# A change to a kernel

A Trainium2 kernel in raw Bass. Each change is traced through the code before it is run; then its result is given, and at the end why.

## The inputs

From the reference program:

~~~python
D_MODEL = 1024
BATCH = 1
SEQ = 256
DEPTH = 2
DEC_BATCH = 8
DEC_SEQ = 4
PAST_LEN = 2048
PAGE_SIZE = 128
MIX_WIDTH = D_MODEL
CONV_WIDTH = MIX_WIDTH // 2
CONV_K = 3
DN_HEADS = 4
DN_HEAD_DIM = (MIX_WIDTH - CONV_WIDTH) // DN_HEADS
DN_WIDTH = DN_HEADS * DN_HEAD_DIM
DN_CONV_K = 4
DN_CHUNK = 64
D_FF = 2816
N_EXPERTS = 8
TOP_K = 2
D_EXPERT = D_FF // 2
N_DENSE = (DEPTH + 1) // 2
N_MOE = DEPTH // 2
DEEPNORM_ALPHA = (2.0 * DEPTH) ** 0.25
DEEPNORM_BETA = (8.0 * DEPTH) ** -0.25
LN_EPS = 1e-5
RMS_EPS = 1e-6
OFF_CB = 0
OFF_CC = OFF_CB + CONV_WIDTH
OFF_CH = OFF_CC + CONV_WIDTH
OFF_QKV = OFF_CH + CONV_WIDTH
OFF_Z = OFF_QKV + 3 * DN_WIDTH
OFF_BETA = OFF_Z + DN_WIDTH
OFF_A = OFF_BETA + DN_HEADS
P_TOTAL = OFF_A + DN_HEADS
kernel_name = 'hymba_conv_gdn_deepnorm_adaln_step'
F32 = jnp.float32
_drawn_inputs = setup_inputs
def setup_inputs(seed: int = 0) -> dict:
    key = jax.random.key(seed)
    ks = jax.random.split(key, 32)
    nrm = jax.random.normal
    d = D_MODEL
    dt = jnp.exp(jax.random.uniform(ks[10], (DEPTH, DN_HEADS), F32, np.log(1e-3), np.log(1e-1)))
    return {
        'x_prompt': nrm(ks[0], (BATCH, SEQ, d), F32),
        'x_sample': nrm(ks[1], (DEC_BATCH, DEC_SEQ, d), F32),
        'state_conv': nrm(ks[2], (DEPTH, DEC_BATCH, CONV_K - 1, CONV_WIDTH), F32),
        'state_dn_conv': nrm(ks[3], (DEPTH, DEC_BATCH, DN_CONV_K - 1, 3 * DN_WIDTH), F32),
        'state_dn': 0.1 * nrm(ks[4], (DEPTH, DEC_BATCH, DN_HEADS, DN_HEAD_DIM, DN_HEAD_DIM), F32),
        'c_prompt': nrm(ks[5], (BATCH, d), F32),
        'c_sample': nrm(ks[6], (DEC_BATCH, d), F32),
        'w_in': nrm(ks[7], (DEPTH, d, P_TOTAL), F32) * d ** -0.5,
        'conv_w': nrm(ks[8], (DEPTH, CONV_K, CONV_WIDTH), F32) * CONV_K ** -0.5,
        'dn_conv_w': nrm(ks[9], (DEPTH, DN_CONV_K, 3 * DN_WIDTH), F32) * DN_CONV_K ** -0.5,
        'a_log': jnp.log(jax.random.uniform(ks[11], (DEPTH, DN_HEADS), F32, 1.0, 16.0)),
        'dt_bias': dt + jnp.log(-jnp.expm1(-dt)),
        'dn_norm_w': 1.0 + 0.02 * nrm(ks[12], (DEPTH, DN_HEAD_DIM), F32),
        'w_out': nrm(ks[13], (DEPTH, MIX_WIDTH, d), F32) * MIX_WIDTH ** -0.5 * DEEPNORM_BETA,
        'w_ada': nrm(ks[14], (DEPTH, d, 6 * d), F32) * d ** -0.5 * 0.2,
        'b_ada': 0.02 * nrm(ks[15], (DEPTH, 6 * d), F32),
        'ln_g': 1.0 + 0.02 * nrm(ks[16], (DEPTH, 2, d), F32),
        'ln_b': 0.02 * nrm(ks[17], (DEPTH, 2, d), F32),
        'w_ff_gate': nrm(ks[18], (N_DENSE, d, D_FF), F32) * d ** -0.5,
        'w_ff_up': nrm(ks[19], (N_DENSE, d, D_FF), F32) * d ** -0.5,
        'w_ff_down': nrm(ks[20], (N_DENSE, D_FF, d), F32) * D_FF ** -0.5 * DEEPNORM_BETA,
        'w_router': nrm(ks[21], (N_MOE, d, N_EXPERTS), F32) * d ** -0.5,
        'b_router': 0.01 * nrm(ks[22], (N_MOE, N_EXPERTS), F32),
        'w_exp_gate': nrm(ks[23], (N_MOE, N_EXPERTS, d, D_EXPERT), F32) * d ** -0.5,
        'w_exp_up': nrm(ks[24], (N_MOE, N_EXPERTS, d, D_EXPERT), F32) * d ** -0.5,
        'w_exp_down': nrm(ks[25], (N_MOE, N_EXPERTS, D_EXPERT, d), F32) * D_EXPERT ** -0.5 * DEEPNORM_BETA,
    }
def setup_inputs(seed=0):
    import zlib
    import numpy as np
    out = dict(_drawn_inputs(seed))
    spreads = {}
    factors = {'dn_norm_w': 7.359, 'b_router': 4.078}
    for name, (base, spread) in spreads.items():
        noise = np.random.default_rng([zlib.crc32(name.encode()), seed]).standard_normal(out[name].shape)
        drawn = base * np.exp(spread * noise) if base else spread * noise
        out[name] = jnp.asarray(drawn.astype(out[name].dtype))
    for name, factor in factors.items():
        out[name] = (out[name] * factor).astype(out[name].dtype)
    return out
~~~

## The kernel

This version passes the check below. Parts that the changes do not touch are left out, as marked.

~~~python
from contextlib import ExitStack
import concourse.bass as bass
from concourse import mybir
F32 = mybir.dt.float32
F32R = mybir.dt.float32r
ALU = mybir.AluOpType
ACT = mybir.ActivationFunctionType
AX_X = mybir.AxisListType.X
P = 128
D = 1024
KT = D // P
NP_ = 256
NSEQ = 8
NT = 4
NS = NSEQ * NT
N = NP_ + NS
DEPTH = 2
CW = 512
CT = CW // P
H = 4
QT = 3 * H
CK, DK = 3, 4
CE = NP_ + CK - 1 + NSEQ * (NT + CK - 1)
DE = NP_ + DK - 1 + NSEQ * (NT + DK - 1)
DS0 = NP_ + DK - 1
CS0 = NP_ + CK - 1
PTOT = 3592
FF = 2816
FT = FF // P
NE = 8
DX = FF // 2
XT = DX // P
QTR = KT // 2
ALPHA = (2.0 * DEPTH) ** 0.25
LN_EPS = 1e-5
RMS_EPS = 1e-6
NU = 9
DEC = 8
C1U = [1, 3, 5, 7, 8]
BLK = 2048
RAW = 6
SPLIT = 2
W_IN = [('k', 8), ('k', 9), ('q', 6), ('q', 7), ('v', 10), ('v', 11),
        ('z', 12), ('z', 13), ('c', 2), ('h', 4), ('c', 3), ('h', 5), ('b', 0), ('b', 1)]
ADA_CB = 6 * D // 512
LEVELS = [2, 4, 8, 16, 32, 64]
GRP = {'A': (2, 3, [0, 1, 2, 3]), 'B': (6, 7, [4, 5, 6, 7]), 'C': (2, 3, [8])}
XCB = -(-DX // 256)
XUP = 2 * XCB
XD_K = [6, XT - 6]
XDB = D // 256
XB = XUP + 2 * XDB
XRAW = 8
XSPLIT = 4
TT = 96
NTT = N // TT
DENSE = 2
CAPS = [min(N, 2 * N // (r + 1)) for r in range(NE)]
CAPS = [c + c % 2 for c in CAPS]
SLOTS = []
SLOT_OFF = {}
for _r in range(DENSE, NE):
    SLOT_OFF[_r] = sum(w_ for _, _, w_ in SLOTS)
    _parts = -(-CAPS[_r] // P)
    for _i in range(_parts):
        SLOTS.append((_r, SLOT_OFF[_r] + _i * (CAPS[_r] // _parts), CAPS[_r] // _parts))
NSLOT = sum(w_ for _, _, w_ in SLOTS)
TILES = {r: [i for i, t in enumerate(SLOTS) if t[0] == r] for r in range(DENSE, NE)}
WMAX = max(CAPS[DENSE:])
UG_CUT = (0, 336, NSLOT)
CHUNK = [4, 4, 3]
DOWN = [(0, 0), (0, 1), (1, 0), (1, 1), (0, 2), (1, 2)]
SUP = 4 * len(CHUNK)
SB = SUP + len(DOWN)
def x_blocks():
    out = []
    for r in range(NE):
        if r < DENSE:
            for b in range(XB):
                if b < XUP:
                    out.append((r, b, KT, min(256, DX - b // 2 * 256)))
                else:
                    out.append((r, b, XD_K[b % 2], 256))
        else:
            for b in range(SB):
                if b < SUP:
                    out.append((r, b, 4, CHUNK[b // 4] * P))
                else:
                    out.append((r, b, CHUNK[DOWN[b - SUP][1]], 512))
    return out
def chunks_of(n_):
    return sum(len(TILES[DENSE + x // len(CHUNK)]) for x in range(n_))
def halves_of(n_):
    return sum(len(TILES[DENSE + x // 2]) for x in range(n_))
XG = x_blocks()
NX = len(XG)
XFIRST = [next(g for g, t in enumerate(XG) if t[0] == r) for r in range(NE)]
def steps_of():
    s = [('start',), ('params',)]
    early = [(0, c) for c in range(ADA_CB)] + [(1, c) for c in range(4)]
    late = [(1, c) for c in range(4, ADA_CB)]
    ada = list(early)
    last = []
    def more_ada(n=1):
        for _ in range(n):
            if ada:
                a = ada.pop(0)
                if last:
                    s.append(('adaT', *last.pop()))
                s.append(('ada', *a))
                last.append(a)
    def flush():
        if last:
            s.append(('adaT', *last.pop()))
    def tile(l, m, t):
        s.append(('pt', l, m, t))
    for l in range(DEPTH):
        if l == 0:
            more_ada(4)
            flush()
        else:
            assert not ada
            ada += late
        fill = [(m, t) for m in range(6, 14) for t in range(2)]
        def filler(n=1):
            for _ in range(n):
                tile(l, *fill.pop(0))
        def cv(g, h):
            s.append(('cv', l, g, h))
        def solve(k, lev):
            s.append((k, l, lev, 'A'))
            s.append((k, l, lev, 'B'))
            if lev == 2:
                s.append((k, l, lev, 'C'))
        def one(*names):
            for name in names:
                s.append((name, l))
        one('st_in')
        s.append(('u', l, 0))
        if l > 0:
            more_ada(2)
        one('st_cp', 'ba')
        tile(l, 0, 0)
        one('ba2')
        tile(l, 0, 1)
        cv('k', 0)
        one('gb')
        tile(l, 1, 0)
        cv('k', 1)
        one('gc')
        tile(l, 1, 1)
        cv('k', 2)
        one('gs')
        cv('k', 3)
        tile(l, 2, 0)
        s.append(('ss', l, 'k'))
        tile(l, 2, 1)
        s.append(('norm', l, 'k'))
        one('gx')
        cv('q', 0)
        tile(l, 3, 0)
        one('kk')
        cv('q', 1)
        more_ada()
        tile(l, 3, 1)
        cv('q', 2)
        one('tokk')
        cv('q', 3)
        one('mt')
        tile(l, 4, 0)
        one('tm')
        s.append(('ss', l, 'q'))
        tile(l, 4, 1)
        solve('X', 2)
        cv('v', 0)
        s.append(('norm', l, 'q'))
        tile(l, 5, 0)
        solve('Y', 2)
        cv('v', 1)
        tile(l, 5, 1)
        solve('X', 4)
        one('gi')
        more_ada()
        solve('Y', 4)
        cv('v', 2)
        one('att', 'xs')
        cv('v', 3)
        filler()
        solve('X', 8)
        one('qd')
        filler()
        solve('Y', 8)
        s.append(('st_out', l, 0))
        if l == 0:
            more_ada()
        else:
            filler()
        solve('X', 16)
        s.append(('st_out', l, 1))
        filler()
        solve('Y', 16)
        s.append(('st_out', l, 2))
        one('sd_in')
        more_ada()
        solve('X', 32)
        one('v8')
        filler()
        solve('Y', 32)
        if l == 0:
            more_ada()
        else:
            filler()
        solve('X', 64)
        filler()
        solve('Y', 64)
        if l == 0:
            more_ada()
        filler()
        one('tokv')
        if l == 0:
            more_ada()
            filler(2)
        filler()
        one('wt')
        filler()
        one('c0')
        filler()
        one('c1')
        if l == 0:
            more_ada()
            filler()
        filler()
        one('c2')
        if l == 0:
            filler()
        filler()
        one('on')
        s.append(('su', l, 0))
        filler()
        one('og')
        s.append(('su', l, 1))
        filler(len(fill))
        one('cs_out')
        for m in range(4):
            for t in range(2):
                s.append(('wo', l, m, t))
            if m == 0:
                one('sd_out')
            if m == 1 or (l == 0 and m == 2):
                more_ada()
        s.append(('lnm', l, 0))
        more_ada()
        s.append(('lnv', l, 0))
        more_ada(1 if l == 0 else 99)
        flush()
        s.append(('u', l, 1))
        s.append(('ffn', l) if l % 2 == 0 else ('moe', l))
        s += [('lnm', l, 1), ('lnv', l, 1)]
    assert not ada and not last
    s.append(('out',))
    return s
STEPS = steps_of()
OUT_BANKS = (0, 1, 2, 3, 6, 7)
def banks_of(step):
    k = step[0]
    one = lambda *b: {x: 1 for x in b}
    if k == 'start':
        return one(*range(8))
    if k == 'params':
        return one(0, 1, 2)
    if k == 'ada':
        return one(4)
    if k == 'adaT':
        return one(5)
    if k in ('ba', 'ba2'):
        return one(7)
    if k == 'st_in':
        return one(6)
    if k in ('pt', 'wo'):
        return one(step[3])
    if k in ('ss', 'gc', 'on'):
        return one(2, 3, 6, 7)
    if k == 'st_out':
        return one(5)
    if k == 'cs_out':
        return one(6)
    if k == 'tokk':
        return one(2, 3, 6)
    if k == 'tokv':
        return one(7, 2, 3)
    if k == 'att':
        return one(6, 7, 2)
    if k == 'kk':
        return one(3, 6, 7)
    if k == 'mt':
        return one(2, 3, 6)
    if k == 'X':
        return one(GRP[step[3]][0])
    if k == 'Y':
        return one(*(GRP[step[3]][:2] if step[2] < 64 else GRP[step[3]][1:2]))
    if k == 'wt':
        return one(2, 3, 6)
    if k == 'c0':
        return one(7, 2, 3)
    if k == 'c1':
        return one(6, 3)
    if k == 'c2':
        return one(7, 2, 3)
    if k == 'su':
        return one(2, 3, 6, 7)
    if k == 'lnm':
        return one(6)
    if k == 'lnv':
        return one(7)
    if k == 'out':
        return one(*OUT_BANKS)
    return {}
def positions():
    n = m = a = 0
    out = []
    for s in STEPS:
        out.append((n, m, a))
        if s[0] == 'ada':
            n, a = n + 2, a + 2
        elif s[0] in ('pt', 'wo') and s[3] == 0:
            n = n + 1
        elif s[0] == 'ffn':
            n, m = n + FFN_BLOCKS, m + FFN_BLOCKS
    return out
UP_CB = FF // 256
UP_ROUNDS = UP_CB // 3
DOWN_K = [8, 8, 6]
FFN_BLOCKS = 2 * UP_CB + 12
POS = positions()
W_SLOT = {_s[:3]: _p[0] % RAW for _s, _p in zip(STEPS, POS) if _s[0] in ('pt', 'wo') and _s[3] == 0}
W_TURN = {_s[:3]: _p[0] // RAW for _s, _p in zip(STEPS, POS) if _s[0] in ('pt', 'wo') and _s[3] == 0}
SPLITS = []
for _s, (_n, _m, _a) in zip(STEPS, POS):
    if _s[0] == 'ffn':
        SPLITS += [(_n + _b, BLK) for _b in range(2 * UP_CB)]
        SPLITS += [(_n + 2 * UP_CB + _b, DOWN_K[_b % 3] * 256) for _b in range(12)]
F0 = next(p[1] for t, p in zip(STEPS, POS) if t[0] == 'ffn')
BY_DVE = [F0 <= x < F0 + FFN_BLOCKS for x in range(len(SPLITS))]
def lo_of(m):
    return ("lo_made_dve" if BY_DVE[m] else "lo_made"), BY_DVE[:m + 1].count(BY_DVE[m])
LOADS = []
_f = [0] * 8
for _s, (_n, _m, _a) in zip(STEPS, POS):
    if _s[0] == 'ada':
        LOADS += [('ada', _a), ('ada', _a + 1)]
    elif _s[0] in ('pt', 'wo') and _s[3] == 0:
        LOADS.append(('tile', _f[1] + 1))
    elif _s[0] == 'ffn':
        LOADS += [('lo', _m + _b) for _b in range(FFN_BLOCKS)]
    for _b, _k in banks_of(_s).items():
        _f[_b] += _k
def slot_freed(slot):
    kind, v = LOADS[max(x for x in range(len(LOADS)) if x % RAW == slot)]
    if kind == 'lo':
        return lo_of(v)
    return ("bank_full1", v) if kind == 'tile' else ("ada_used", v + 1)
M_END = FFN_BLOCKS
def rep(ap, at, n):
    a = ap.unsqueeze(at)
    shape = list(a.shape)
    shape[at] = n
    return a.broadcast_to(shape)
def program(nc, ins, outs, steps=None):
    steps = STEPS if steps is None else steps
    with ExitStack() as ctx:
        def sb(name, shape, dt=F32):
            return ctx.enter_context(nc.sbuf_tensor(name, shape, dt))
        sems = {}
        def S(name):
            if name not in sems:
                sems[name] = ctx.enter_context(nc.semaphore(name))
            return sems[name]
        bank = [ctx.enter_context(nc.psum_tensor(f"bank{i}", [P, 512], F32)) for i in range(8)]
        full = [S(f"bank_full{i}") for i in range(8)]
        read = [S(f"bank_read{i}") for i in range(8)]
        raw = sb("raw", [P, RAW, BLK])
        raw_at = nc.sbuf_base - 4 * RAW * BLK
        hi = [sb(f"hi{i}", [P, BLK], F32R) for i in range(SPLIT)]
        hi_at = nc.sbuf_base - 4 * SPLIT * BLK
        lo = [sb(f"lo{i}", [P, BLK], F32R) for i in range(SPLIT)]
        lo_at = nc.sbuf_base - 4 * SPLIT * BLK
        xT = sb("xT", [P, KT, N])
        UH = sb("UH", [P, KT, N], F32R)
        uh_at = nc.sbuf_base - 4 * KT * N
        um_at = nc.sbuf_base
        UL = sb("UL", [P, KT, N], F32R)
        UM = nc.alloc_sbuf_tensor_at("UM", [P, KT, N], F32, offset=um_at)
        ul_at = nc.sbuf_base - 4 * KT * N
        mod = sb("mod", [P, 2, 6 * KT, 1 + NSEQ])
        pT = sb("pT", [P, 3, P])
        ident = sb("ident", [P, P])
        ones = sb("ones", [P, P])
        tri = sb("tri", [P, P])
        eps = sb("eps", [P, 3])
        mask_at = (nc.sbuf_base + 63) // 64 * 64
        tri4 = sb("tri4", [P, P])
        blk4 = sb("blk4", [P, P])
        lows = sb("lows", [P, P])
        lows4 = sb("lows4", [P, P])
        lev = {s: sb(f"lev{s}", [P, P]) for s in [1] + LEVELS}
        lev1T = sb("lev1T", [P, P])
        sel = sb("sel", [P, 1 + NSEQ])
        mask8 = sb("mask8", [P, NSEQ])
        hm = sb("hm", [P, H])
        cT = sb("cT", [P, KT, 32])
        par = sb("par", [P, 2, 2, NU])
        wba = sb("wba", [P, 2, KT, 32])
        small = sb("small", [P, 256])
        adas = sb("adas", [P, 512])
        pb = sb("pb", [P, N + P])
        KV8 = sb("KV8", [P, 2, P])
        CSC = sb("CSC", [P, CT, 2 * (1 + NSEQ)])
        splits = sum(FFN_BLOCKS for x in steps if x[0] == 'ffn')
        base = nc.sbuf_base
        base = (base + 63) // 64 * 64
        limit = nc.sbuf_usable_end
        def at(name, off, shape, dt=F32):
            n = 1
            for x in shape[1:]:
                n *= x
            assert base + 4 * (off + n) <= limit, (name, base + 4 * (off + n) - limit)
            return nc.alloc_sbuf_tensor_at(name, shape, dt, offset=base + 4 * off)
        U = P * NU
        o = 0
        EXT_O = o; o += 4096
        QKV_O = o; o += QT * N
        CH_O = o; o += CT * CE
        Z_O = o; o += H * N
        T_O = o; o += U
        TT_O = o; o += U
        ATT_O = o; o += U
        KD_O = o; o += U
        VB_O = o; o += U
        R_O = o; o += 5 * P
        WT_O = o; o += 4 * P
        WQ_O = o; o += 2 * P
        QD_O = o; o += 4 * P
        SP_O = o; o += 4 * P
        CB_O = o; o += (4 * DE + 7) // 8 * 8
        EG_O = o; o += 5 * P
        CT_O = o; o += 2 * KT
        EXT = at("EXT", EXT_O, [P, QT, DE])
        SD = at("SD", EXT_O, [P, NSEQ, H, P])
        QKV = at("QKV", QKV_O, [P, QT, N])
        M = nc.alloc_sbuf_tensor_at("M", [P, NU, P], F32, offset=uh_at)
        MT = nc.alloc_sbuf_tensor_at("MT", [P, NU, P], F32, offset=uh_at + 4 * U)
        V = at("V", QKV_O + 2 * U, [P, NU, P])
        OT = at("OT", QKV_O, [P, H, N])
        RBO = at("RBO", QKV_O + U, [P, H, N])
        CH = at("CH", CH_O, [P, CT, CE])
        Z = at("Z", Z_O, [P, H, N])
        Tm = at("Tm", T_O, [P, NU, P])
        GS = nc.alloc_sbuf_tensor_at("GS", [P, NU, P], F32, offset=lo_at)
        TTm = at("TTm", TT_O, [P, NU, P])
        GI = nc.alloc_sbuf_tensor_at("GI", [P, NU, P], F32, offset=lo_at + 4 * BLK)
        U32 = at("U32", T_O, [P, KT, N])
        NST = nc.alloc_sbuf_tensor_at("NST", [3 * 9, QT * P], F32, offset=hi_at + 4 * BLK)
        NSC = at("NSC", T_O, [2 * 9, CT * P])
        ATT = at("ATT", ATT_O, [P, NU, P])
        RB = at("RB", ATT_O, [P, H, N])
        SIN = nc.alloc_sbuf_tensor_at("SIN", [3 * NSEQ, QT * P + CW], F32, offset=hi_at + 4 * BLK)
        SQQ = nc.alloc_sbuf_tensor_at("SQQ", [P, H, N], F32, offset=hi_at + 4 * BLK)
        KD = at("KD", KD_O, [P, NU, P])
        SQ = at("SQ", KD_O, [P, H, N])
        VB = at("VB", VB_O, [P, NU, P])
        GU = at("GU", VB_O, [P, NU, P])
        VX = at("VX", VB_O, [P, NSEQ, P])
        R = at("R", R_O, [P, 5, P])
        WT = at("WT", WT_O, [P, H, P])
        WQ = at("WQ", WQ_O, [P, 2, P])
        QD = at("QD", QD_O, [P, H, P])
        SP = at("SP", SP_O, [P, H, P])
        CB = at("CB", CB_O, [P, 4, DE])
        WM = nc.alloc_sbuf_tensor_at("WM", [P, H, NSEQ, 36], F32, offset=lo_at)
        QM = nc.alloc_sbuf_tensor_at("QM", [P, H, NSEQ, 36], F32, offset=lo_at + 4 * BLK)
        X = nc.alloc_sbuf_tensor_at("X", [P, NU, P], F32, offset=hi_at)
        SQO = at("SQO", CB_O, [P, H, N])
        EG = at("EG", EG_O, [P, 5, P])
        CTM = nc.alloc_sbuf_tensor_at("CTM", [P, 2, N], F32, offset=hi_at + 4 * U)
        YTM = nc.alloc_sbuf_tensor_at("YTM", [P, CE], F32, offset=hi_at + 4 * (U + 2 * N))
        XAM = at("XAM", CT_O, [P, 2, KT])
        CST = at("CST", WT_O, [P, QT, 27])
        XIN = at("XIN", 0, [P, 3, D])
        PIN = at("PIN", 3 * D, [P, 3, P])
        CIN = at("CIN", 3 * D + 3 * P, [1 + NSEQ, D])
        CSI = at("CSI", 3 * D + 3 * P + D, [1 + NSEQ, D])
        ROW = at("ROW", 3 * D + 3 * P + 2 * D, [1, 16])
        PBR = at("PBR", 3 * D + 3 * P + 2 * D + 16, [P, 2, 2, H])
        PTM = at("PTM", 3 * D + 3 * P + 2 * D + 32, [P, 4, H])
        XSQ = at("XSQ", TT_O, [P, KT, N])
        LNM = at("LNM", TT_O + KT * N, [P, N])
        LNR = at("LNR", TT_O + KT * N + N, [P, N])
        WTM = at("WTM", TT_O + KT * N + 2 * N, [P, 2, NS])
        UAB = at("UAB", TT_O + KT * N + 2 * N + 2 * NS, [P, 2, KT, 1 + NSEQ])
        XAB = at("XAB", TT_O + KT * N + 2 * N + 2 * NS + 2 * KT * (1 + NSEQ), [P, 2, KT])
        HH = at("HH", 0, [P, FT, N], F32R)
        HL = at("HL", FT * N, [P, FT, N], F32R)
        SG = at("SG", 2 * FT * N, [P, 2, N])
        HF = at("HF", 2 * FT * N + 2 * N, [P, 2, N])
        WR = at("WR", QD_O, [P, KT, NE])
        BR = at("BR", QD_O + KT * NE, [1, NE])
        WTM2 = at("WTM2", 2 * FT * N + 4 * N, [P, 2, NS])
        def at_m(name, off, shape, dt=F32):
            n = 1
            for x in shape[1:]:
                n *= x
            assert mask_at + 4 * (off + n) <= limit, (name, mask_at + 4 * (off + n) - limit)
            return nc.alloc_sbuf_tensor_at(name, shape, dt, offset=mask_at + 4 * off)
# ... lines 514 to 521 left out
        XHH = at_m("XHH", o, [P, XT, N], F32R); o += XT * N
        XHL = at_m("XHL", o, [P, XT, N], F32R); o += XT * N
        UTH = at_m("UTH", 0, [TT, NTT, D], F32R)
        UTL = at_m("UTL", NTT * D, [TT, NTT, D], F32R)
        SGX = at_m("SGX", 0, [P, 2, 512])
        HFX = at_m("HFX", 1024, [P, 2, 512])
        YSH = at_m("YSH", 2048, [P, 2, D], F32R)
        YSL = at_m("YSL", 4096, [P, 2, D], F32R)
        XSG = at_m("XSG", o, [P, 2, N]); o += 2 * N
        XHF = at_m("XHF", o, [P, 2, N]); o += 2 * N
        GB = at_m("GB", o, [P, N]); o += N
# ... lines 533 to 535 left out
        ST = at_m("ST", o, [P, len(SLOTS), N], F32R); o += len(SLOTS) * N
        UG = at_m("UG", o, [P, KT, NSLOT]); o += KT * NSLOT
        OH = at_m("OH", o, [TT, NTT, NSLOT], F32R)
        DG = at_m("DG", o + (NTT * NSLOT + 7) // 8 * 8, [TT, DENSE, NTT, TT])
        UGH = at_m("UGH", o, [P, KT, WMAX], F32R)
        UGL = at_m("UGL", o + KT * WMAX, [P, KT, WMAX], F32R); o += 2 * KT * WMAX
        YTM2 = at_m("YTM2", o, [P, 2, NS]); o += 2 * NS
        HHX = nc.alloc_sbuf_tensor_at("HHX", [P, XT, WMAX], F32R, offset=uh_at)
        HLX = nc.alloc_sbuf_tensor_at("HLX", [P, XT, WMAX], F32R, offset=ul_at)
        LG = at_m("LG", o, [NE, N]); o += N
        IOTA = at_m("IOTA", o, [TT, WMAX]); o += WMAX
        IDX = at_m("IDX", o, [P, NE]); o += NE
        PR = at_m("PR", o, [TT, NTT, NE]); o += NTT * NE
        EQ = at_m("EQ", o, [TT, NTT, NE]); o += NTT * NE
        SEL = at_m("SEL", o, [TT, NTT, NE]); o += NTT * NE
        SE2 = at_m("SE2", o, [TT, NTT, NE]); o += NTT * NE
        POSM = at_m("POSM", o, [TT, NTT, NE]); o += NTT * NE
        POSR = at_m("POSR", o, [TT, NTT, NE]); o += NTT * NE
        GATR = at_m("GATR", o, [TT, NTT, NE]); o += NTT * NE
        PP = at_m("PP", o, [TT, NTT, NE, NE]); o += NTT * NE * NE
        RNK = at_m("RNK", o, [TT, NE, NE]); o += NE * NE
        RNX = at_m("RNX", o, [TT, NE, NE]); o += NE * NE
        KEY = at_m("KEY", o, [TT, NE]); o += NE
        NLE = at_m("NLE", o, [TT, NE]); o += NE
        RED = at_m("RED", o, [TT, 8]); o += 8
        EID = at_m("EID", o, [TT, NE], mybir.dt.int32); o += NE
        GSL = at_m("GSL", o, [P, len(SLOTS)]); o += len(SLOTS)
        YO = at("YO", 0, [P, 3, D])
        block = ctx.enter_context(nc.Block())
        def x_raw(g):
            return raw_x[g % XRAW][:, 0:XG[g][2] * XG[g][3]]
        def x_lo(dve, g):
            dve.wait_ge(S("x_hi_made"), g + 1)
            dve.tensor_tensor(lo_x[g % XRAW][:, 0:XG[g][2] * XG[g][3]], x_raw(g),
                              hi_x[g % XSPLIT][:, 0:XG[g][2] * XG[g][3]].bitcast(F32),
                              ALU.subtract).then_inc(S("x_lo_made"), 1)
        def walk(fn):
            fills = [0] * 8
            for i, s in enumerate(steps):
                fn(s, i, list(fills))
                for b, n in banks_of(s).items():
                    fills[b] += n
        def w_src(s):
            l, m = s[1], s[2]
            if s[0] == 'pt':
                c = W_IN[m][1] * 256
                return ins['w_in'][l, :, c:c + 256].rearrange("(k p) n -> p k n", p=P)
            return ins['w_out'][l, :, m * 256:m * 256 + 256].rearrange("(k p) n -> p k n", p=P)
        @block.sync
        def _(sp):
            owner = []
            def freed_by(kind):
                k, v = kind
                if k == 'lo':
                    return lo_of(v)
                return ("bank_full1", v) if k == 'tile' else ("ada_used", v + 1)
            def load(dst_cols, src, kind):
                n = len(owner)
                if n >= RAW:
                    name, v = freed_by(owner[n - RAW])
                    sp.wait_ge(S(name), v)
                sp.dma_start(dst_cols, src).then_inc(S(f"raw_full{n % RAW}"), 16)
                owner.append(kind)
            def step(s, i, base):
                n, m, a = POS[i]
                k = s[0]
                l = s[1] if len(s) > 1 else 0
                if k == 'start':
                    for c in range(3):
# ... lines 605 to 640 left out
                    def up_src(w, j):
                        return w[:, bass.ds(j * 256, 256)].rearrange("(k p) n -> p k n", p=P)
                    def dst(n, kk):
                        return raw[:, n % RAW, 0:kk * 256].rearrange("p (k n) -> p k n", k=kk)
# ... lines 645 to 699 left out
            def then(ins_):
                count[0] += 1
                ins_.then_inc(S("pool_step"), 1)
                pool.wait_ge(S("pool_step"), count[0])
            def keep(t, pattern, base_, cm, op=ALU.is_ge, fill=0.0):
                then(pool.affine_select(out=t, in_=t, compare_op=op, fill=fill, base=base_,
                                        pattern=pattern, channel_multiplier=cm))
# ... lines 707 to 751 left out
        def _(pe):
            def fill(base, b, nth=1):
                if base[b] + nth - 1 > 0:
                    pe.wait_ge(read[b], base[b] + nth - 1)
            def mm3(out, wh, wl, xh, xl, start, stop):
                pe.matmul(out, wh, xh, start=start, stop=False)
                pe.matmul(out, wl, xh, start=False, stop=False)
                return pe.matmul(out, wh, xl, start=False, stop=stop)
            def tiles(base, b, t, m, kt, xh, xl, start=True, stop=True, nth=1, last=True):
                s_ = m % SPLIT
                wh = hi[s_][:, 0:kt * 256].rearrange("p (k n) -> p k n", k=kt)
                wl = lo[s_][:, 0:kt * 256].rearrange("p (k n) -> p k n", k=kt)
                for k in range(kt):
                    mm = mm3(bank[b][:, 0:N], wh[:, k, t * P:t * P + P], wl[:, k, t * P:t * P + P],
                             xh[:, k, :], xl[:, k, :], start and k == 0, stop and k == kt - 1)
                return mm
            def x_tiles(b, t, g, xh, xl, start=True, stop=True):
                _, _, kk, w_ = XG[g]
                wh = hi_x[g % XSPLIT][:, 0:kk * w_].rearrange("p (k n) -> p k n", k=kk)
                wl = lo_x[g % XRAW][:, 0:kk * w_].rearrange("p (k n) -> p k n", k=kk)
                for k in range(kk):
                    mm = mm3(bank[b][:, 0:N], wh[:, k, t * P:t * P + P], wl[:, k, t * P:t * P + P],
                             xh[:, k, :], xl[:, k, :], start and k == 0, stop and k == kk - 1)
                return mm
            def slot_tiles(out, g, xh, xl, start, stop):
                _, _, kk, w_ = XG[g]
                wh = hi_x[g % XSPLIT][:, 0:kk * w_].rearrange("p (k n) -> p k n", k=kk)
                wl = lo_x[g % XRAW][:, 0:kk * w_].rearrange("p (k n) -> p k n", k=kk)
                for k in range(kk):
                    pe.matmul(out, xh[:, k, :], wh[:, k, :], start=start and k == 0, stop=False)
                    pe.matmul(out, xh[:, k, :], wl[:, k, :], start=False, stop=False)
                    mm = pe.matmul(out, xl[:, k, :], wh[:, k, :], start=False, stop=stop and k == kk - 1)
                return mm
            def mean_part(d):
                return pe.matmul(bank[6][:, 0:N], ones[:, :], xT[:, d, :], start=(d == 0), stop=(d == KT - 1))
            def sum_rows(src, b):
                return pe.matmul(bank[b][:, 0:N], ones[:, :], src, start=True, stop=True)
            def step(s, i, base):
                n, m, a = POS[i]
                k = s[0]
                l = s[1] if len(s) > 1 else 0
                if k == 'start':
                    pe.wait_ge(S("ident_made"), 1)
# ... lines 795 to 865 left out
                    def part(t, ds):
                        for d in ds:
                            if k == 'pt':
                                x_ = UM[:, d, :]
                            else:
                                x_ = CH[:, d, 0:N] if d < CT else OT[:, d - CT, :]
                            mm = pe.matmul(bank[t][:, 0:N], w_[:, d, t * P:t * P + P], x_, start=(d == 0), stop=(d == KT - 1))
                        return mm
# ... lines 874 to 1008 left out
                elif k == 'c2':
# ... lines 1010 to 1022 left out
                    pe.matmul(bank[3][:, 0:P], WQ[:, 1, :], ident[:, :], start=False, stop=True).then_inc(full[3], 1)
                elif k == 'su':
                    q = s[2]
                    pe.wait_ge(S("vx_made"), l + 1)
                    for b in (2, 3, 6, 7):
                        fill(base, b)
                    for h, b in enumerate((2, 3, 6, 7)):
                        pe.matmul(bank[b][:, :], KD[32 * h:32 * h + 32, DEC, :],
                                  VX[32 * h:32 * h + 32, 4 * q:4 * q + 4, :], start=True, stop=True).then_inc(full[b], 1)
                elif k == 'on':
                    pe.wait_ge(S("o_squared"), l + 1)
                    for h, b in enumerate((2, 3, 6, 7)):
                        fill(base, b)
                        sum_rows(SQO[:, h, :], b).then_inc(full[b], 1)
                elif k == 'cs_out':
                    pe.wait_ge(S("cs_taken"), l + 1)
                    fill(base, 6)
# ... lines 1040 to 1075 left out
                    def up_block(r, b, first):
                        name, v = lo_of(m + b)
                        pe.wait_ge(S(name), r * 6 + v)
                        pair = b % 2
                        c = b // 2
                        if not (first and c == 0):
                            pe.wait_ge(S("ffn_gate_read") if pair == 0 else S("ffn_up_read"), r * 3 + c)
                        for t in range(2):
                            mm = tiles(None, 2 * pair + t, t, m + b, KT, UH, UL)
                        mm.then_inc(S("ffn_mm"), 1)
# ... lines 1086 to 1110 left out
                elif k == 'moe':
# ... lines 1112 to 1163 left out
                    def slot_masks(i):
                        r, off, w_ = SLOTS[i]
                        if i >= 2:
                            pe.wait_ge(S("st_read"), i - 1)
                        for c in range(NTT):
                            pe.transpose(bank[6 + i % 2][0:w_, c * TT:c * TT + TT],
                                         OH[:, c, off:off + w_].bitcast(F32), ident[0:TT, 0:TT])
                        for c in range(NTT):
                            mm = pe.matmul(bank[6 + i % 2][0:w_, N:N + 1], OH[:, c, off:off + w_].bitcast(F32),
                                           GATR[:, c, r:r + 1], start=(c == 0), stop=(c == NTT - 1))
                        mm.then_inc(S("st_full"), 1)
                    for g in range(XFIRST[DENSE]):
# ... lines 1176 to 1190 left out
                        else:
# ... lines 1192 to 1195 left out
                            if r == 0 and b == XUP:
                                pe.wait_ge(S("st_read"), len(SLOTS))
                            if b % 2 == 0 and (cb > 1 or r > 0):
                                pe.wait_ge(S("y_scaled"), r * XDB + (cb - 1))
# ... lines 1200 to 1202 left out
                        mm.then_inc(S("x_mm"), 1)
                        if r == 0 and 1 <= b <= len(SLOTS):
                            slot_masks(b - 1)
                    def turn_h(r, ci):
# ... lines 1207 to 1222 left out
                    def scatter(r, pair, banks):
                        for x, b in enumerate(banks):
                            d = 2 * pair + x
                            for t, i in enumerate(TILES[r]):
                                w_ = SLOTS[i][2]
                                pe.matmul(bank[b][:, 0:N], YSH[0:w_, t, d * P:d * P + P], ST[0:w_, i, :],
                                          start=(t == 0), stop=False)
                                mm = pe.matmul(bank[b][:, 0:N], YSL[0:w_, t, d * P:d * P + P], ST[0:w_, i, :],
                                               start=False, stop=(t == len(TILES[r]) - 1))
                        mm.then_inc(S("sc_full"), 1)
                    for g in range(XFIRST[DENSE], NX):
# ... lines 1234 to 1291 left out
        def _(act):
            def got(base, b, nth=1):
                act.wait_ge(full[b], base[b] + nth)
            stores = {}
            def store(dst, src, name):
                stores[name] = stores.get(name, 0) + 16
                act.dma_start(dst, src).then_inc(S(name), 16)
            def hi_part(m):
                n, cols = SPLITS[m]
                act.wait_ge(S(f"raw_full{n % RAW}"), 16 * (n // RAW + 1))
                act.activation(hi[m % SPLIT][:, 0:cols], raw[:, n % RAW, 0:cols], ACT.Copy).then_inc(S("hi_made"), 1)
            def x_hi(g):
                q = g % XSPLIT
                act.wait_ge(S(f"x_full{g % XRAW}"), 16 * (g // XRAW + 1))
                if g >= XSPLIT:
                    act.wait_ge(S("x_mm"), g - XSPLIT + 1)
                act.activation(hi_x[q][:, 0:XG[g][2] * XG[g][3]], x_raw(g), ACT.Copy).then_inc(S("x_hi_made"), 1)
            def past_in(l):
                act.dma_start(SIN[0:24, 0:QT * P], ins['state_dn_conv'][l].rearrange("s k c -> (s k) c")).then_inc(S("past_loaded"), 16)
                act.dma_start(SIN[0:16, QT * P:], ins['state_conv'][l].rearrange("s k c -> (s k) c")).then_inc(S("past_loaded"), 16)
            def scale_x(ab):
                for d in range(KT):
                    op = act.activation(xT[:, d, :], xT[:, d, :], ACT.Identity, bias=ab[:, 1, d:d + 1],
                                        scale=ab[:, 0, d:d + 1])
                op.then_inc(S("x_scaled"), 1)
            def rsqrt(dst, src_banks, base, scale, eps_col, name):
                for i_, b in enumerate(src_banks):
                    got(base, b)
                    act.activation(dst[:, i_, :] if dst.shape[1] != N else dst[:, :], bank[b][:, 0:N], ACT.Ln,
                                   bias=eps[:, eps_col:eps_col + 1], scale=scale).then_inc(read[b], 1)
                act.wait_ge(read[src_banks[-1]], base[src_banks[-1]] + 1)
                act.activation(dst[:, :, :] if dst.shape[1] != N else dst[:, :],
                               dst[:, :, :] if dst.shape[1] != N else dst[:, :], ACT.Exp, scale=-0.5).then_inc(S(name), 1)
            def step(s, i, base):
                n, m, a = POS[i]
                k = s[0]
                l = s[1] if len(s) > 1 else 0
                if k == 'start':
                    act.wait_ge(S("c_loaded"), 32)
# ... lines 1331 to 1444 left out
                elif k == 'c2':
# ... lines 1446 to 1449 left out
                    act.activation(SQO[:, :, :], OT[:, :, :], ACT.Square).then_inc(S("o_squared"), 1)
                elif k == 'on':
                    rsqrt(RBO, (2, 3, 6, 7), base, 1.0 / P, 1, "o_norm")
                elif k == 'sd_out':
                    act.wait_ge(S("s2_made"), l + 1)
                    store(outs[4][l, 0].rearrange("h k v -> k h v"), SP[:, :, :], "sp_stored")
                    act.wait_ge(S("sd_made"), l + 1)
                    store(outs[7][l].rearrange("s h k v -> k s h v"), SD[:, :, :, :], "sd_stored")
                elif k == 'cs_out':
                    got(base, 6)
                    act.copy(NSC[:, :], bank[6][0:18, :]).then_inc(read[6], 1)
# ... lines 1461 to 1505 left out
                elif k == 'moe':
# ... lines 1507 to 1510 left out
                    def ut_hi(x):
                        act.wait_ge(S("ut_full"), x + 1)
                        act.copy(UTH[:, x // 2, x % 2 * 512:x % 2 * 512 + 512], bank[x][0:TT, :]).then_inc(S("uth_made"), 1)
# ... lines 1514 to 1527 left out
                    for g in range(XFIRST[DENSE]):
# ... lines 1529 to 1540 left out
                        elif b < XUP:
                            act.wait_ge(S("xhf_made"), r * XCB + (j + 1))
                            act.activation(XHH[:, 2 * j:2 * j + n_t, :], XHF[:, 0:n_t, :], ACT.Copy).then_inc(S("xhh_made"), 1)
                        if r == 0 and 1 <= b <= len(SLOTS):
                            i = b - 1
                            n_ = SLOTS[i][2]
# ... lines 1547 to 1600 left out
        def _(dve):
            count = [0]
            def then(ins_):
                count[0] += 1
                ins_.then_inc(S("dve_step"), 1)
                dve.wait_ge(S("dve_step"), count[0])
            def got(base, b, nth=1):
                dve.wait_ge(full[b], base[b] + nth)
            def halves(row, width):
                s0 = NP_ + width
                return row[:, width:s0], row[:, s0:].rearrange("p (s t) -> p s t", s=NSEQ)[:, :, width:]
            def add_scaled(src, d, l, g, tmp):
                gate = mod[:, l, g * KT + d, :]
                dve.scalar_tensor_tensor(xT[:, d, 0:NP_], src[:, 0:NP_], gate[:, 0:1], xT[:, d, 0:NP_],
                                         ALU.mult, ALU.add)
                then(dve.tensor_tensor(tmp.rearrange("p (s t) -> p s t", s=NSEQ),
                                       src[:, NP_:N].rearrange("p (s t) -> p s t", s=NSEQ),
                                       rep(gate[:, 1:], 2, NT), ALU.mult))
                return dve.tensor_tensor(xT[:, d, NP_:N], tmp, xT[:, d, NP_:N], ALU.add)
            def low(n, m, r, b):
                s_ = (m + b) % SPLIT
                cols = BLK if b < 2 * UP_CB else DOWN_K[(b - 2 * UP_CB) % 3] * 256
                dve.wait_ge(S("hi_made"), r * 6 + (m + b + 1))
                dve.tensor_tensor(lo[s_][:, 0:cols], raw[:, (n + b) % RAW, 0:cols],
                                  hi[s_][:, 0:cols].bitcast(F32), ALU.subtract).then_inc(S("lo_made_dve"), 1)
            dve.wait_ge(S("ident_made"), 1)
            def step(s, i, base):
                n, m, a = POS[i]
                k = s[0]
                l = s[1] if len(s) > 1 else 0
                w = lambda j, n_=NU: small[:, j:j + n_]
                if k == 'start':
# ... lines 1633 to 1659 left out
                elif k == 'u':
# ... lines 1661 to 1672 left out
                    U = UM if s[2] == 0 else U32
# ... lines 1674 to 1718 left out
                elif k in ('pt', 'wo'):
# ... lines 1720 to 1731 left out
                    else:
# ... lines 1733 to 1749 left out
                        elif what == 'b':
                            j = blk_ * 2 + t
                            wk = lambda q: pT[:, 1, 96 + (l * CK + q) * CT + j:97 + (l * CK + q) * CT + j]
                            W_ = CE - CK + 1
# ... lines 1754 to 1765 left out
                elif k == 'cv':
# ... lines 1767 to 1772 left out
                    W_ = DE - DK + 1
# ... lines 1774 to 1867 left out
                elif k == 'X':
                    b, _, us = GRP[s[3]]
                    n_ = len(us)
                    got(base, b)
                    dve.tensor_tensor(X[:, us[0]:us[0] + n_, :], bank[b][:, 0:n_ * P].rearrange("p (u t) -> p u t", t=P),
                                      rep(lev[s[2]][:, :], 1, n_), ALU.mult).then_inc(read[b], 1)
                    dve.wait_ge(read[b], base[b] + 1)
                elif k == 'Y':
                    b, bt, us = GRP[s[3]]
                    n_ = len(us)
                    for t_, bb in ((Tm, b), (TTm, bt)):
                        if t_ is Tm and s[2] == 64:
# ... lines 1880 to 1903 left out
                elif k == 'c2':
# ... lines 1905 to 1914 left out
                    dve.nop().then_inc(S("s2_made"), 1)
                elif k == 'su':
                    q = s[2]
                    s4 = slice(4 * q, 4 * q + 4)
# ... lines 1919 to 2033 left out
                    def ut_lo(x):
                        dve.wait_ge(S("uth_made"), x + 1)
                        v = slice(x % 2 * 512, x % 2 * 512 + 512)
                        dve.tensor_tensor(UTL[:, x // 2, v], bank[x][0:TT, :], UTH[:, x // 2, v].bitcast(F32),
                                          ALU.subtract).then_inc(S("utl_made"), 1)
# ... lines 2039 to 2112 left out
                    def add_slots(n_, pair, banks):
                        dve.wait_ge(S("sc_full"), n_ + 1)
                        for x, b in enumerate(banks):
                            op = add_scaled(bank[b], 2 * pair + x, l, 5, YTM2[:, x, :])
                        op.then_inc(S("sc_read"), 1)
# ... lines 2118 to 2164 left out
_INS = ['x_prompt', 'x_sample', 'state_conv', 'state_dn_conv', 'state_dn', 'c_prompt', 'c_sample',
        'w_in', 'conv_w', 'dn_conv_w', 'a_log', 'dt_bias', 'dn_norm_w', 'w_out', 'w_ada', 'b_ada', 'ln_g', 'ln_b',
        'w_ff_gate', 'w_ff_up', 'w_ff_down', 'w_router', 'b_router', 'w_exp_gate', 'w_exp_up', 'w_exp_down']
_OUTS = [(1, NP_, D), (NSEQ, NT, D), (DEPTH, 1, CK - 1, CW), (DEPTH, 1, DK - 1, QT * P), (DEPTH, 1, H, P, P),
         (DEPTH, NSEQ, CK - 1, CW), (DEPTH, NSEQ, DK - 1, QT * P), (DEPTH, NSEQ, H, P, P)]
def kernel(**inputs):
# ... lines 2171 to 2176 left out
    for name in _INS:
        a = _np.ascontiguousarray(inputs[name])
        arrays[f"in_{name}_dram"] = a
        ins[name] = nc.dram_tensor(f"in_{name}_dram", a.shape, _mybir.dt.from_np(a.dtype), kind="ExternalInput").ap()
    for i, shape in enumerate(_OUTS):
        outs.append(nc.dram_tensor(f"out_{i}_dram", shape, _mybir.dt.float32, kind="ExternalOutput").ap())
    program(nc, ins, outs)
    r = _run(nc, [arrays], core_ids=[0])
    return tuple(r.results[0][f"out_{i}_dram"] for i in range(len(_OUTS)))
~~~

## The check

Each version is built for the chip and then run in the instruction-level simulator with its race detector on. The run must end, and the outputs must be finite and agree with the reference within bounds. A version can fail by a data race, a semaphore race, a deadlock, NaN or inf, wrong values, a read of memory that it has not written, or a refusal by the build. The simulator fills memory that was never written with NaN and refuses most reads of bytes that still belong to an earlier tile. The race detector takes semaphore waits and drains, with what follows from them, as order. Queue order serves between TensorE's matmuls and transposes, except in the row-tile case below; on another engine it does not order a compute instruction's write after an earlier compute instruction's read, whatever the distance. It also counts as data races, when nothing orders them, two engines on one PSUM bank and 32-partition quadrant, reads included; two matmuls from different row tiles of one tiling mode into one bank and quadrant; and two Pool instructions in which different Q7 cores both read or both write the same 16 partitions, the cores being counted from each operand's start partition. A wait on an engine's compute instruction covers its earlier compute instructions. Most reads of SBUF or PSUM bytes last written under another tensor's name are refused, padding included.

## Change 1, to the kernel above

~~~diff
--- before.py
+++ after.py
@@ -233,21 +233,20 @@
         one('c2')
         if l == 0:
             filler()
-        filler()
-        one('on')
-        s.append(('su', l, 0))
+        filler(len(fill) - 1)
+        one('cs_out', 'on')
         filler()
         one('og')
-        s.append(('su', l, 1))
-        filler(len(fill))
-        one('cs_out')
+        s.append(('su', l, 0))
         for m in range(4):
             for t in range(2):
                 s.append(('wo', l, m, t))
             if m == 0:
-                one('sd_out')
+                s.append(('su', l, 1))
             if m == 1 or (l == 0 and m == 2):
                 more_ada()
+            if m == 2:
+                one('sd_out')
         s.append(('lnm', l, 0))
         more_ada()
         s.append(('lnv', l, 0))
~~~

### Trace

1. The single hunk, in `steps_of`, reorders steps after `c2`.
- `filler()` becomes `filler(len(fill) - 1)`: all but one remaining `pt` tile run before `on` (banks 0, 1, raw slots).
- `cs_out` (bank 6, `NSC`, `cs_taken`) moves ahead of `on` and ahead of the last `pt`.
- `su` 0 (banks 2, 3, 6, 7; `KD`, `VX`, `SD`, `vx_made`) moves from after `on` to after `og`.
- `su` 1 moves to after `wo` m=0.
- `sd_out` (`s2_made`, `sd_made`) moves from m=0 to m=2.

2. Filler count. `fill` has 16 entries, (6,0) to (13,1). Layer 0 before the hunk: one before X8, one before Y8, one before Y16, one before Y32, one before Y64, one before `tokv` (6); 2+1 before `wt` (9); before `c0` (10); before `c1` (11); 1+1 before `c2` (13); the `l == 0` one (14). `filler(1)` issues (13,0), and the last `filler()` issues (13,1). Layer 1: 2, +1 before X16, +1, +1, +1 before X64, +1, +1 (8), then before `wt`, `c0`, `c1`, `c2` (12). `filler(3)` issues (12,0), (12,1), (13,0), and the last is (13,1). No pop from an empty list occurs. The order of `pt`, `wo` and `ada` is unchanged, so `POS`, `W_SLOT` and `LOADS` keep their values.

3. Bank counts. `walk` recomputes `fills` from the new order. Bank 6 goes `c1`, `cs_out`, `on`, `su` 0, `su` 1, `lnm`; banks 2, 3, 7 go `c2`, `on`, `su` 0, `su` 1. PE calls `fill(base, b)` in each printed step, ACT increments `read[6]` at the `cs_out` copy and `read[b]` in `rsqrt`. Each fill thus waits for the previous reader.

4. Data of `cs_out`. By `W_IN`, m=8..11 are `c` and `h`, m=12, 13 are `b`. The conv state rests on the `c` and `h` tiles, the last being (11,1), issued before `cs_out` in both layers. Only `b` tile (13,1) follows it. The DVE lines that fill `CSC` and raise `cs_taken` are left out.

5. `NSC` sits at `T_O`, as do `Tm` and `U32`. Is the earlier ACT write unordered with PE reads of `Tm`? `got(base, 6)` waits on PE's `cs_out` fill, which is queued after `wt`, `c0`, `c1`, `c2`; a wait on an instruction covers its earlier ones. DVE's `Y` accesses precede `cs_taken`, which PE waits for first. `U32` is written at `u` 1, later than before relative to the `NSC` store.

6. `su` 0 after `og`. Does anything between overwrite `KD` or `VX`? `KD_O` also holds `SQ` and `VB_O` holds `VB`, `GU`, all used by `ss`, `gb` to `c1`, earlier steps. The printed `b` branch shows no destination; `SQO` and `CB` share `CB_O`. Is `SQO` clobbered before `on` reads it? In layer 0 the passing order also runs (12,1), (13,0) between `c2` and `on`, and `YTM` lies at `hi_at`; the writing lines are left out. `OT` at `QKV_O` and `RBO` at `QKV_O + U` lie apart from `KD`, `VX` and `SD`.

7. `vx_made`: PE waits for `l + 1`. Its increment is in unprinted lines. `VX` overlays `VB`, read up to `c1`, and both new positions are later on every queue.

8. Row tiles in `su`. The four matmuls take partitions 32h to 32h+32 into banks 2, 3, 6, 7, one bank each. The Trainium skill, PSUM page, says different row tiles may not use one bank at once without software ordering. The new PE neighbours are `pt` (13,1) and `wo` tiles, in banks 0 and 1. The next full-array write to bank 6 is `mean_part` in `wo` m=1; its guarding lines are left out, with `lnm` still listed in `banks_of` for bank 6. From `su` 0 to `su` 1 each bank passes through `read[b]`.

9. Deadlock? PE at `cs_out` waits on DVE `cs_taken`, which follows DVE's handling of (11,1), already issued by PE. ACT at `sd_out` waits on `sd_made` from DVE's `su` 1, which needs PE's `su` 1 after `wo` (0,1); all precede m=2 on each queue. PE `wo` needs `og` and (13,1), both earlier on DVE. No cycle forms.

10. `sd_out` later. `SP` and `SD` are read by the store nearer to `lnm`. `XSQ` spans `TT_O` for 2304 elements, and `LNM`, `LNR`, `WTM`, `UAB`, `XAB` follow up to about 3100, inside `TTm`, `ATT` and `KD`. `KD_O` is `TT_O` + 2304, so `LNM` overlays `KD`, and `WTM` at +2880 to +2944 is `KD` elements 576 to 640, unit 4. `su` reads unit `DEC` = 8, elements 1024 to 1152; `XAB` ends at 2944+144+16 = 3104, element 800. If `wo` m=0 writes `WTM` before `su` 1, the bytes PE reads in `KD[:, 8, :]` stay untouched. `VX` at `TT_O` + 3456 is also clear. `HH` covers `SD` and is written in `ffn`; the waits on `sd_stored` are left out.

11. Weighing. Counts, banks and aliases close on the printed lines. The riskiest new access is `su` 1 reading `KD` after `wo` m=0, whose `WTM` scratch overlays `KD`; it closes on the slice `KD[32 * h:32 * h + 32, DEC, :]`, which starts at element 1024, past 800. Remaining risk lies in unprinted DVE lines of `cs_out`, `og` and `su`. The version is expected to pass.

Verdict before the run: it passes the check (chance of passing: 70 in 100).

### Result

The version passed the check. It also gave the right result on a Trainium2 chip.

## Why change 1 passed

A near version failed with a data race:

~~~text
RaceCondition: Single-core race (core 0)
WRITE(out_4_dram) without proper synchronization with prior op WRITE(out_4_dram) that updates sp_stored to 16, but this WRITE only waited on sp_stored >= 0. Both are SDMA packets (numbered per (queue, engine) ring, over the whole run, in the order their producers registered them): prior is packets on HWDGE queue of Activation (qActDynamicHW) engines 0,1,2,3,4,5,6,7,8,9,10,11,12,13,14,15 (#7 on engine 0); current is packets on HWDGE queue of Activation (qActDynamicHW) engines 0,1,2,3,4,5,6,7,8,9,10,11,12,13,14,15 (#9 on engine 0): same ring (engine 0), but no packet from #7 up to (not including [cut]
[cut]
~~~

From that version to this one:

~~~diff
--- before.py
+++ after.py
@@ -244,6 +244,4 @@
             if m == 0:
                 s.append(('su', l, 1))
-            if m == 0:
-                one('sd_out')
             if m == 1 or (l == 0 and m == 2):
                 more_ada()
~~~

The weak place is `sd_out`. Its ACT code waits only on `s2_made`, then calls `store(outs[4][l, 0]..., SP[:, :, :], "sp_stored")`. `store` increments the semaphore by 16 and contains no wait. The step is therefore safe only when each layer's slice is stored once. The change keeps that so: it removes `one('sd_out')` under `if m == 0:` and adds it under `if m == 2:`.

The near version kept both lines, so `outs[4][l, 0]` was stored twice per layer. The message shows two writes of `out_4_dram` on `qActDynamicHW`: the first raises `sp_stored` to 16, the layer 0 value, and the second waited only on `sp_stored >= 0`. The two layers store disjoint slices `outs[4][l, 0]`, so these are the m=0 and m=2 stores of layer 0. The `outs[7]` store is doubled in the same way, but the printed message does not name it.

The deciding rule is in the message and in the Trainium skill, "DMA: Bandwidth & Descriptors": DMAs on one queue start in order, but an earlier write may be unfinished when a later one completes, and only the completion semaphore orders them. In the original kernel the single `one('sd_out')` per layer gave the same protection. Both stores likely carry the same `SP` bytes; no chip run of the near version is shown.

The trace in hindsight. Steps 2, 3 and 10 decided it: 14 and 12 tiles issued before the hunk, and scratch ending at `KD` element 800, below unit 8 at 1024. Step 1 recorded that `sd_out` moves, but no step stated that `store` holds no wait and needs one issue per layer, the point the near version broke. Steps 4 to 10 rested partly on left-out lines: `cs_taken`, the users of `SQ`, `VB` and `GU`, `vx_made`, the bank 6 guard in `wo` m=1, the source of `sd_made`, the `sd_stored` waits. The pass settles those doubts for this order in the simulator, and the chip run gave the right result.

To carry over. When a step that stores to DRAM is moved in a schedule list, count how often it appears per layer afterwards. Two DMAs to the same output bytes need to be ordered, for example by a wait on the first one's completion semaphore, even on the same queue.
